# A change to a kernel

A Trainium2 kernel in Tile. Each change is traced through the code before it is run; then its result is given, and at the end why.

## The inputs

From the reference program:

~~~python
D_MODEL = 4096
BATCH = 1
SEQ = 256
DEPTH = 1
N_BRANCHES = 2
POOL_WIDTH = D_MODEL // 2
CONV_WIDTH = D_MODEL // 2
POOL_WINDOWS = (2, 4, 8, 16)
N_POOL_GROUPS = len(POOL_WINDOWS)
POOL_GROUP_DIM = POOL_WIDTH // N_POOL_GROUPS
CONV_K = 3
NORM_EPS = 1e-6
SPLIT_SIZES = (POOL_WIDTH, POOL_WIDTH, CONV_WIDTH, CONV_WIDTH, CONV_WIDTH, CONV_WIDTH,
               N_BRANCHES * D_MODEL)
PROJ_WIDTH = sum(SPLIT_SIZES)
SPLIT_POINTS = tuple(int(v) for v in np.cumsum(SPLIT_SIZES)[:-1])
kernel_name = "hybrid_pool_shortconv_gated_merge"
_drawn_inputs = setup_inputs
def setup_inputs(seed: int = 0) -> dict:
    key = jax.random.key(seed)
    ks = jax.random.split(key, 11)
    d = D_MODEL
    x = jax.random.normal(ks[0], (BATCH, SEQ, d), jnp.float32)
    norm_w = 1.0 + 0.02 * jax.random.normal(ks[1], (DEPTH, d), jnp.float32)
    w_in = jax.random.normal(ks[2], (DEPTH, d, PROJ_WIDTH), jnp.float32) * d ** -0.5
    pool_w = jax.random.normal(ks[3], (DEPTH, N_POOL_GROUPS, POOL_GROUP_DIM, POOL_GROUP_DIM), jnp.float32) * POOL_GROUP_DIM ** -0.5
    pool_scale = 1.0 + 0.1 * jax.random.normal(ks[4], (DEPTH, POOL_WIDTH), jnp.float32)
    conv_w = jax.random.normal(ks[5], (DEPTH, CONV_K, CONV_WIDTH), jnp.float32) * CONV_K ** -0.5
    conv_b = 0.02 * jax.random.normal(ks[6], (DEPTH, CONV_WIDTH), jnp.float32)
    gate_b = 0.02 * jax.random.normal(ks[7], (DEPTH, N_BRANCHES, d), jnp.float32)
    w_branch = jax.random.normal(ks[8], (DEPTH, N_BRANCHES, POOL_WIDTH, d), jnp.float32) * POOL_WIDTH ** -0.5
    w_out = jax.random.normal(ks[9], (DEPTH, d, d), jnp.float32) * d ** -0.5
    final_norm_w = 1.0 + 0.02 * jax.random.normal(ks[10], (d,), jnp.float32)
    return {"x": x, "norm_w": norm_w, "w_in": w_in, "pool_w": pool_w,
            "pool_scale": pool_scale, "conv_w": conv_w, "conv_b": conv_b,
            "gate_b": gate_b, "w_branch": w_branch, "w_out": w_out,
            "final_norm_w": final_norm_w}
def setup_inputs(seed=0):
    import zlib
    import numpy as np
    out = dict(_drawn_inputs(seed))
    spreads = {}
    factors = {'norm_w': 3.857, 'conv_b': 40.237, 'gate_b': 8.0, 'final_norm_w': 8.125, 'pool_scale': 8.0}
    for name, (base, spread) in spreads.items():
        noise = np.random.default_rng([zlib.crc32(name.encode()), seed]).standard_normal(out[name].shape)
        drawn = base * np.exp(spread * noise) if base else spread * noise
        out[name] = __import__('jax').numpy.asarray(drawn.astype(out[name].dtype))
    for name, factor in factors.items():
        out[name] = (out[name] * factor).astype(out[name].dtype)
    return out
~~~

## The kernel

This version passes the check below. Parts that the changes do not touch are left out, as marked.

~~~python
from collections import deque
from contextlib import ExitStack
import concourse.bass as bass
import concourse.tile as tile
from concourse import mybir
from concourse.masks import make_identity
from concourse._compat import with_exitstack
F32 = mybir.dt.float32
F32R = mybir.dt.float32r
BF16 = mybir.dt.bfloat16
AF = mybir.ActivationFunctionType
ALU = mybir.AluOpType
P = 128
T = 256
D = 4096
HALF = D // 2
NU = 1024
NH = 512
# ... lines 19 to 27 stand in the diff
TICK = 6
WARM, WARM_1, WARM_2 = 10, 8, 0
DIRECT_LAST = (1,)
PACE = 5
RWAIT = 10
TAIL = 3
@with_exitstack
def hybrid_block(ctx: ExitStack, tc: tile.TileContext, x, x_t, norm_t, w_first, w_in, pool_w, pool_scale,
# ... lines 36 to 40 left out
    def act(dst, src, func=AF.Copy, **kw):
        return pin(nc.scalar.activation(dst, src, func, **kw))
# ... lines 43 to 46 left out
    def add(dst, a, b):
        return tt(dst, a, b, ALU.add)
    def sub(dst, a, b):
        return tt(dst, a, b, ALU.subtract)
# ... lines 51 to 56 left out
    def move_add(dst, src):
        return pin(nc.gpsimd.dma_start(dst, src, accum_op=ALU.add))
# ... lines 59 to 61 left out
    dram = ctx.enter_context(tc.tile_pool(name="dram", bufs=1, space=bass.MemoryType.DRAM))
    def sb(name, shape, dt=F32):
        return const.tile(shape, dt, name=name)
    arena = sb("arena", [P, (4 * NP_X + 7 * NS_X + 2 * NB) * KB], F32R)
    ring = sb("ring", [P, PAGES * 4 * KB], F32R)
# ... lines 67 to 73 stand in the diff
    par_n = sb("par_n", [P, 32])
    par = sb("par", [P, 64])
# ... lines 76 to 81 stand in the diff
    y_d = dram.tile([2, 2, P, 4, 2, T], F32, name="y_d")
    m_d = dram.tile([4, P, 4, 2, T], F32, name="m_d")
    z_d = dram.tile([2, P, 2, NU], F32, name="z_d")
    o_d = dram.tile([3, P, 2, NU], F32, name="o_d")
    lower, upper = {}, {}
    def close(place):
        if place:
            place["stack"].close()
            place.clear()
    def replace_by(name, place=upper):
        close(upper)
        close(place)
        place["stack"] = stack = ExitStack()
        ctx.enter_context(stack)
        return stack.enter_context(tc.tile_pool(name=name, bufs=1))
    Y = replace_by("y", lower).tile([P, 2, NU], F32, name="Y")
    xrows = xf.rearrange("(t p) d -> p t d", p=P)
    xhome = (R, E, Y, R)
    def xc(a, b=None):
        q = flat(xhome[a // 4])[:, a % 4 * 2 * T:((b or a + 1) - 1) % 4 * 2 * T + 2 * T]
        return q if b else q.rearrange("p (k c) -> p k c", k=2)
    def load_x(a, b, queue=None):
        pin((queue or nc.sync).dma_start(xc(a, b), x_t[:, a:b].rearrange("p q k c -> p (q k c)")))
    def flat(q):
# ... lines 106 to 114 stand in the diff
        n = 9 if i < NB else 7
        o = (4 * NP_X + 7 * i + 2 * min(i, NB)) * KB
        return arena[:, o:o + n * KB].rearrange("p (a o c) -> p a o c", a=2, o=n)
    def sp_slot(i):
        o = (4 * NP_X + 7 * i + 2 * min(i, NB)) * KB
        return arena[:, o:o + 4 * KB].rearrange("p (a k t c) -> p a k t c", a=2, k=2, t=2)
    Q3, Q5, Q6, Q7, A12, A22, A11, A21 = range(8)
    class Operand:
# ... lines 123 to 130 stand in the diff
            self.pages, self.head = pages, 0
            self.used = [False] * pages
        def alloc(self, n):
            block = [(self.head + i) % self.pages for i in range(n)]
            if any(self.used[i] for i in block):
# ... lines 136 to 144 left out
    def runs(block):
        out = []
        for i, pg in enumerate(block):
            if out and out[-1][1] + out[-1][2] == pg:
                out[-1][2] += 1
            else:
                out.append([i, pg, 1])
# ... lines 152 to 155 left out
    def high(pg):
        return ring[:, 4 * KB * pg:4 * KB * pg + NH]
    def low(pg):
        return ring[:, 4 * KB * pg + NH:4 * KB * (pg + 1)]
    def split_act(block, src):
        for i, m, d in parts_of(block):
            act(d[:, :, 0], src[:, i:i + m])
    def split_sub(block, src):
        for i, m, d in parts_of(block):
            sub(d[:, :, 1], src[:, i:i + m], d[:, :, 0].bitcast(F32))
    def place_of_sum(i):
        return (E, R)[i // 2][:, i % 2].rearrange("p (i n) -> p i n", i=2)
    class Step:
        def __init__(self, unit, kind, src=None, op=None, **kw):
            self.unit, self.kind, self.src, self.op = unit, kind, src, op
# ... lines 171 to 173 left out
            self.pre, self.post, self.first = [], [], []
        def micros(self):
            r = None if self.src is None else self.raw
            def half(n):
                def f(block):
                    self.blocks[n] = block
                    q = r.rearrange("p (k n) -> p k n", k=2)[:, :, n * NH:(n + 1) * NH]
                    if self is steps[0]:
                        for k in range(2):
# ... lines 183 to 185 left out
                            sub(low(block[k]), q[:, k], high(block[k]).bitcast(F32))
                        return
                    split_act(block, q)
                    split_sub(block, q)
                return f
            if self.kind == "P":
                self.blocks = [None] * 2
                return self.pre + [(2, None, half(0)), (2, None, half(1))] + self.post
# ... lines 194 to 219 stand in the diff
                    split_act(block, R.rearrange("p t (n c) -> p (t n) c", c=NH))
                    split_sub(block, R.rearrange("p t (n c) -> p (t n) c", c=NH))
                return [(4, lambda: self.unit.flags.get("base"), parts)]
            if self.kind == "M":
                g = self.g
                e = E[:, g].rearrange("p (o c) -> p o c", o=2)
                def weights(block):
                    self.bw = block
                    q = r.rearrange("p (k n) -> p k n", k=4)
                    split_act(block, q)
                    split_sub(block, q)
                def pooled(block):
                    self.ba = block
                    split_act(block, e)
                    split_sub(block, e)
                return [(4, None, weights), (2, lambda: self.unit.flags.get(f"pooled{g}"), pooled)]
        def groups(self):
            gs = []
            if self in steps[0:2]:
                for n in range(2):
                    order = ((0, 0), (1, 0), (0, 1), (1, 1), (2, 0), (2, 1)) if self is steps[0] and n == 0 else (
                        [(i, k) for i in range(3) for k in range(2)])
                    for i, k in order:
                        for t in range(2):
                            ah, al = self.op.standing(k, t)
                            h, l = high(self.blocks[n][k]), low(self.blocks[n][k])
                            gs.append([("E", t, n), [((ah, h), (al, h), (ah, l))[i]], None])
# ... lines 247 to 276 left out
    class Unit:
        def __init__(self, name, src, seq, ops, epi, scaled=False, before=None, dst=None):
# ... lines 279 to 292 left out
            main = [st for st in self.steps if st.kind in "PS"]
# ... lines 294 to 296 left out
            for st in main:
# ... lines 298 to 302 left out
                else:
                    for b in (("F", 0, 0), ("E", 0, 0), ("E", 0, 1), ("F", 0, 1), ("F", 1, 0), ("F", 1, 1),
                              ("E", 1, 1)):
                        self.total[b] = self.total.get(b, 0) + 3
        def closed(self, *banks):
            return all(self.seen.get(b, 0) == self.total.get(b, 0) for b in banks)
    SHARED = [("F", t, n) for t in range(2) for n in range(2)]
    def bank_of(b):
        kind, t, n = b
        return PF[2 * t + n] if kind == "F" else PE[t][n]
    def shared(i):
        return PF[i]
    def evacuate(u, t, n):
        dst = E if u.s else u.dst
        kw = dict(scale=rin[:, t:t + 1]) if u.scaled else {}
        act(dst[:, t, n * NH:(n + 1) * NH], PE[t][n], **kw)
    def joins(u, early=True):
        u.flags["joined"] = True
        def q(t, n):
            return u.dst[:, t, n * NH:(n + 1) * NH]
        def first():
            act(q(0, 1), shared(0))
            add(q(1, 0), q(0, 1), shared(3))
        more = [] if u.added is None or not early else [lambda: move_add(u.dst, u.added)]
        return [first, lambda: add(q(1, 1), q(1, 0), shared(2)), lambda: sub(q(0, 0), shared(1), q(1, 0)),
                lambda: sub(q(1, 0), q(0, 0), shared(2))] + more
    def join(u):
        for f in joins(u, False):
            f()
# ... lines 332 to 337 stand in the diff
        return f
    def r_done(n=2):
        def f():
            sums_from[1] = now[0] + n
        return f
    def combine(u):
        d = u.dst
        if u.s:
            early = u.flags.get("joined")
            if not early:
                join(u)
            if u.name.startswith(('cu1', 'cz', 'pz')):
                queue.append(lambda: move_add(d, E))
                queue.extend(gap(9))
                if u.name == "cu1":
                    queue.append(e_done())
            elif u.name in ['g0_0', 'o0']:
                queue.append(lambda: [move_add(d[:, t], E[:, t]) for t in range(2)])
                if not early:
                    queue.append(lambda: [move_add(d[:, t], u.added[:, t]) for t in range(2)])
                queue.extend(gap(10 if early else 21))
                if u.name[0] == 'g':
                    queue.append(e_done())
            elif u.halves:
                if u.added is not None and early:
                    queue.extend(gap(12 if u.name[0] == 'o' else 12))
                queue.extend(halves(lambda t: add(d[:, t], d[:, t], E[:, t])))
                if u.name[0] == 'g':
                    queue.append(e_done())
                if u.added is not None and not early:
                    queue.append(lambda: move_add(d, u.added))
                    queue.extend(gap(12 if u.name[0] == 'o' else 12))
            elif u.name.startswith("b1"):
                for t in range(2):
                    add(d[:, t], d[:, t], E[:, t])
            else:
                add(d, d, E)
                if u.name[:2] == "cc":
                    queue.append(e_done())
        u.flags["base"] = True
    def transposes(src, done):
# ... lines 379 to 384 stand in the diff
                        pin(nc.tensor.transpose(shared(j)[:, i * T + t * P:i * T + (t + 1) * P],
                                                src[:, t, c:c + P], ident))
                done(j)
            items.append(f)
# ... lines 389 to 394 left out
    def chan(tile_):
        return tile_.rearrange("p a n -> p (a n)").rearrange("p (b t) -> p b t", t=T)
    def bankview(j):
        return shared(j).rearrange("p (b t) -> p b t", t=T)
    def gap(n):
        return [None] * n
    def sigmoid_mul():
        return gap(4) + [lambda: act(E, R, AF.Sigmoid)] + gap(1) + [lambda: mul(R, R, E)]
    units = []
    def make_ops(np_, ns_, p_regions, s_regions):
        ops = []
        for i in range(np_):
            r = p_regions[i]
            v = p_slot(r[1]) if r[0] == "p" else sp_slot(r[1])
            ops.append(Operand("P", v, r))
        for i in range(ns_):
            ops.append(Operand("S", s_slot(s_regions[i][1]), s_regions[i]))
        return ops
    def standing_p(o):
        return lambda k, t: (o.view[:, 0, 1 - k, t], o.view[:, 1, 1 - k, t])
    def standing_s(o, places):
        return lambda k, t: (o.view[:, 0, places[k][t]], o.view[:, 1, places[k][t]])
    x_ops = make_ops(NP_X, NS_X, [("p", i) for i in range(NP_X)], [("s", i) for i in range(NS_X)])
    ny = NP_Y[0] + NS_Y[0]
    spare = [("s", i) for i in range(NB)] + [("s", i) for i in range(NB + sum(NS_Y), NS_X)]
    pl = [("p", i) for i in range(NP_X)] + spare
    y_ops = [make_ops(NP_Y[n], NS_Y[n], pl[n * NP_Y[0]:][:NP_Y[n]],
                      [("s", NB + n * NS_Y[0] + i) for i in range(NS_Y[n])]) for n in range(2)]
    m_ops = make_ops(NP_X, NS_X, [("p", i) for i in range(NP_X)], [("s", i) for i in range(NS_X)])
    def in_place(o):
        return Operand("P", sp_slot(o.region[1]), o.region)
    y_last = [y_ops[n][:NP_Y[n]] + [in_place(o) for o in y_ops[n][NP_Y[n]:]] for n in range(2)]
    all_ops = list(dict.fromkeys(x_ops + y_ops[0] + y_ops[1] + y_last[0] + y_last[1] + m_ops))
    for o in all_ops:
        o.standing = standing_p(o)
    def direct_at(i):
        return 7 if i < NP_X + NB else 0
    for i in range(NP_X, NP_X + NS_X):
        d = direct_at(i)
# ... lines 434 to 505 stand in the diff
                seq = [(k, next(pairs_s) if k == 'S' else i) for k, i in seq]
        units.append(Unit(name, src, seq, x_ops, epi, scaled=True, **kw))
        return units[-1]
    def conv_units(c, first=False):
        base = 2 * HALF + c * NU
        def c_epi(u):
            items = gap(1) + [lambda: mul(R, R, Y)] + gap(8)
            def taps(j):
# ... lines 514 to 518 left out
                for s in (1, 2):
                    for i in range(2):
                        b = 2 * j + i
                        col = 16 * (2 - s) + 8 * c + b
                        stt(y[:, b, s:], v[:, i, 0:T - s], par[:, col:col + 1], y[:, b, s:], ALU.mult, ALU.add)
            for f in transposes(R, taps):
# ... lines 525 to 529 left out
        def z_epi(u):
            return sigmoid_mul() + [lambda: move(z_d[c], R), e_done(), r_done(RWAIT)]
        def b_epi(u):
            return [lambda: move(E, z_d[c])] + gap(6) + [lambda: mul(R, R, E), e_done()] + gap(3) + transposes(R, gate) + [
# ... lines 534 to 546 left out
    def make_bands(c):
        nonlocal sa, Y
        if c == 0:
            close(upper)
            close(lower)
            sa = replace_by("own", {}).tile([P, 8, P], F32, name="sa")
# ... lines 553 to 555 left out
            upper.update(bands=pool.tile([P, 2, T], F32R, name="bands"), edge=pool.tile([P, 2, P], F32R, name="edge"))
# ... lines 557 to 582 left out
    def band_sums(st):
        c = st.band
        for b in range(8):
            g = b // 4
            o = shared(b // 2)[:, (b % 2) * T:(b % 2 + 1) * T]
            cs = slice(b % 4 * P, (b % 4 + 1) * P)
# ... lines 589 to 602 left out
    def mix(st):
        g = st.g
        for t in range(2):
            o = shared(2 * g + t)
            for k in range(4):
                pg, at = st.ba[k // 2], slice(k % 2 * T + t * P, k % 2 * T + (t + 1) * P)
# ... lines 609 to 612 left out
        cs = slice(g * NH, (g + 1) * NH)
        for t in range(2):
            mul(R[:, t, cs], shared(2 * g + t), Y[:, t, cs])
        if g == 1:
# ... lines 617 to 619 left out
            queue.extend(gap(3) + transposes(R, copy) + [lambda: put(y_d[0, c], chan(E)), e_done(8), r_done()])
    def gate_unit(n, c, before=None):
# ... lines 622 to 624 left out
        def epi(u):
            return gap(1) + [
                lambda: act(R, R, AF.Sigmoid), lambda: move(gates_d[n, c], R), r_done(RWAIT)]
        seq = None
        u = in_unit(f"g{n}_{c}", 6 * HALF + n * D + c * NU, epi, seq=seq, before=start)
        u.halves = True
        u.added = gate_b[0, n, None, None, c * NU:(c + 1) * NU].to_broadcast([P, 2, NU])
        return u
    def branch_unit(n, c):
        def epi(u):
            if n == 0:
                return gap(2) + [lambda: mul(Y, R, Y), e_done(), r_done()]
# ... lines 637 to 639 left out
            return items + [lambda: (mul(R[:, 0], R[:, 0], E[:, 0]), add(R[:, 0], R[:, 0], Y[:, 0])), lambda: (mul(R[:, 1], R[:, 1], E[:, 1]), add(R[:, 1], R[:, 1], Y[:, 1])), e_done()] + gap(4) + pairs(
                transposes(R, copy)) + [
                lambda: c < 3 and put(m_d[c], chan(Y)), lambda: merged.update({c: now[0] + (STORED if c < 3 else 0)}), r_done()]
        def src(i):
            return wbr[n, c, i]
        direct = c == 3 and n in DIRECT_LAST
        units.append(Unit(f"b{n}_{c}", src, seq_yp if direct else seqs_y[n], y_last[n] if direct else y_ops[n], epi,
# ... lines 647 to 653 stand in the diff
            move(Y[:, 0], final_norm_w[None, cs].to_broadcast([P, NU]))
        def epi(u):
            def square():
                for t in range(2):
                    act(E[:, t], R[:, t], AF.Square, accum_out=ossq[:, t, c:c + 1])
            return gap(1) + [
# ... lines 660 to 666 stand in the diff
            units[-1].added = xrows[:, :, cs]
        return units[-1]
    def ready(o):
        o.ready = True
    def fill_p(o, src):
        return [lambda: act(o.view[:, 0], src),
                lambda: (sub(o.view[:, 1], src, o.view[:, 0].bitcast(F32)), ready(o))]
    def sums_s(q, parts):
        a12, a22, a11, a21 = parts
        sub(q[:, Q5], a21, a22)
        sub(q[:, Q6], q[:, Q5], a11)
        sub(q[:, Q7], a11, a21)
        add(q[:, Q3], a12, q[:, Q6])
    def fill_s(o, parts, groups):
        n = o.view.shape[2]
        groups = [(0, sa[:, 0:4])] + groups
        def split(part):
            for at, g in groups:
                m = min(g.shape[1], n - at)
                h = o.view[:, 0, at:at + m]
                if part == 0:
                    act(h, g[:, 0:m])
                else:
                    sub(o.view[:, 1, at:at + m], g[:, 0:m], h.bitcast(F32))
            o.ready = part == 1
        return [lambda: sums_s(sa, parts), lambda: split(0), lambda: split(1)]
    def fill_direct(o, src):
        if o.kind == "P":
            def split(part):
# ... lines 696 to 725 left out
    now, filled, units_done = [0], [0], [False]
    LANDING, STORED = 8, 7
    def pop_fill(force=False):
# ... lines 729 to 745 left out
        used = [f.st for f in fills if f.at is not None]
        st = next((q for q in stages if not any(q is u for u in used)), None)
        to_come = [f for f in fills if f.at is None and not isinstance(f, Direct) and f.ready()]
        if st is not None and to_come:
            nxt = next((f for f in to_come if f.free()), None if used else to_come[0])
            if nxt is not None:
                nxt.fetch(st)
    def later(o, src, free, ready):
        fills.append(Fill(o, src, free, ready))
    conv_units(0, first=True)
    conv_units(1)
    with_band = []
    for c in range(2):
        with_band.append(pool_units(c))
    for n_, c_ in [(n_, c_) for c_ in range(4) for n_ in range(2)]:
        gate_unit(n_, c_)
    last_x = units[-1]
# ... lines 763 to 765 left out
    last_y = units[-2], units[-1]
    for c in range(4):
        out_unit(c)
    def insert(u, c, owner):
# ... lines 770 to 784 stand in the diff
            seq[-1].closing = True
        u.steps = seq
    for c in range(2):
        i = units.index(with_band[c])
        insert(units[i + 1], c, units[i])
    steps = [s for u in units for s in u.steps]
    for u in units:
        for s in u.steps:
            s.host = u
    last = units[-1]
    assert all(s.kind == "P" for s in last.steps[-TAIL:])
    tail = last.steps[-TAIL:]
    for u in units:
        u.steps[-1].ending = True
        u.steps[0].opening = u is not units[0]
    def uses(o):
        return sum(1 for s in steps if s.op is o)
# ... lines 802 to 805 left out
    by_region = {o.region: o for o in x_ops}
    pin(nc.vector.memset(warm, 0.0))
    make_identity(nc, ident)
    pin(nc.gpsimd.memset(ones, 1.0))
    def warm_up(n):
        for _ in range(n):
            pin(nc.tensor.matmul(shared(3)[:, 0:2 * P], warm[:, 0:P], warm, start=True, stop=True))
# ... lines 813 to 816 left out
    sums_x = shared(2)[:, 0:2]
    def rstd():
        m, d = sb("mean", [P, 2]), sb("dev_x", [P, 2])
        pin(nc.vector.tensor_scalar(out=m, in0=sums_x, scalar1=1.0 / D, scalar2=EPS, op0=ALU.mult, op1=ALU.add))
# ... lines 821 to 824 left out
        stt(rin, m, 1.5, rin, ALU.add, ALU.mult)
    sq = sa.rearrange("p o c -> p (o c)")
    def square(c):
        src = xc(2 * c, 2 * c + 2)
# ... lines 829 to 836 stand in the diff
    def sum_squares():
        for t in range(2):
            pin(nc.tensor.matmul(sums_x[:, t:t + 1], sq[:, t * P:(t + 1) * P], ones[:, 0:1], start=True, stop=True))
    def diagonals():
        for t, q in enumerate((diag, std)):
            pin(nc.vector.tensor_scalar(out=q, in0=ident, scalar1=rin[:, t:t + 1], scalar2=None, op0=ALU.mult))
    def spread():
        for t, q in enumerate((diag, std)):
            pin(nc.tensor.matmul(shared(2)[:, t * P:(t + 1) * P], ones, q, start=True, stop=True))
    def spread_out():
        pin(nc.vector.tensor_copy(rbc, shared(2)[:, 0:T]))
        pin(nc.vector.reciprocal(out=std, in_=rbc[:, 0:P]))
    def col(p, k):
        return par_n[:, 2 * p + k:2 * p + k + 1]
    def x_direct(p):
        o = x_ops[p]
        b = xc(p)
        for part in range(2):
            for k in range(2):
                q = b[:, k].rearrange("p (t c) -> p t c", t=2)
                if o.kind == "P":
                    h, l = (o.view[:, a, 1 - k] for a in range(2))
                else:
                    at = (direct_at(p), A12)[k]
                    h, l = (o.view[:, a, at:at + 2] for a in range(2))
                if part == 0 and p == 0 and k == 0:
                    pin(nc.vector.tensor_scalar(out=h, in0=q, scalar1=col(p, k), scalar2=None, op0=ALU.mult))
                elif part == 0:
                    act(h, q, scale=col(p, k))
                else:
                    stt(l, q, col(p, k), h.bitcast(F32), ALU.mult, ALU.subtract)
        o.ready = True
# ... lines 869 to 882 stand in the diff
            sub(o.view[:, 1, a:b], sa[:, a:b], o.view[:, 0, a:b].bitcast(F32))
    def before(i, fn, *args):
# ... lines 885 to 894 stand in the diff
    for i, c in squares.items():
        after(i, square, c)
    before(6, load_x, 12, 16)
    before(6, load, par, conv_t)
    at(10, sum_squares)
    at(10, rstd)
    at(10, diagonals)
    at(10 + 1, spread)
    at(10 + 1, spread_out)
# ... lines 904 to 909 stand in the diff
    for i, s in enumerate(loaded):
        s.load_index = i
    state = dict(limit=0, nl=0, np=0, micros=None, prepared=0, now=0, mm=0)
    queue = deque()
    def issue_load(s):
        i = s.load_index
        r = raw[:, i % NRAW]
        if s.kind == "M":
            load(r.rearrange("p (k n) -> p k n", k=4), s.src)
        elif i == 0:
            q = r.rearrange("p (k n) -> p k n", k=2)
            load(q[:, 0, 0:NH], w_first[0, 0, 0])
            load_x(0, 1)
            for n, k in ((0, 1), (1, 0), (1, 1)):
                load(q[:, k, n * NH:(n + 1) * NH], w_first[0, n, k])
        elif i == 1:
            for n in range(2):
                load(r.rearrange("p (k n) -> p k n", k=2)[:, :, n * NH:(n + 1) * NH],
                     w_first[1, n].rearrange("k p n -> p k n"))
        elif s.slot is not None:
            load(r[:, NH:4 * NH], s.src.rearrange("p k n -> p (k n)")[:, NH:4 * NH])
        else:
# ... lines 932 to 939 stand in the diff
        while True:
            moved = False
            nl = state["nl"]
            if nl < len(loaded) and (nl < NRAW or loaded[nl - NRAW].split):
# ... lines 944 to 946 left out
                    load_x(*x_with[nl])
                moved = True
            while helped and (helped[0].prepared or helped[0].load_index < state["nl"] + LATEST):
                helped.pop(0)
# ... lines 951 to 957 stand in the diff
                    w, v = t.src.rearrange("p k n -> p (k n)"), place_of_sum(at)
                    load(v, w[:, None, 0:NH].to_broadcast([P, 2, NH]))
                    adding.append((state["nl"] + WAIT, t, v, w[:, NH:3 * NH]))
                    moved = True
            while adding and (adding[0][0] <= state["nl"] or adding[0][1].load_index < state["nl"]):
                _, t, v, w = adding.popleft()
                move_add(v.rearrange("p i n -> p (i n)"), w)
                t.added = True
                moved = True
            i = state["np"]
            if i < len(steps) and i <= state["limit"]:
                s = steps[i]
                if s.src is None or s.raw is not None:
# ... lines 971 to 980 left out
                    if not state["micros"]:
                        s.prepared = s.split = True
                        state["micros"] = None
                        state["np"] += 1
                        moved = True
# ... lines 986 to 998 stand in the diff
    sums_in = [None] * 4
    running = [None]
    def tick():
        if queue:
# ... lines 1003 to 1006 left out
    def multiply(u, st, group):
        b, mm, release = group
        ps = bank_of(b)
        for lhs, rhs in mm:
            n = u.seen.get(b, 0)
            pin(nc.tensor.matmul(ps, lhs, rhs, start=n == 0, stop=n == u.total[b] - 1))
            u.seen[b] = n + 1
        rg.release(*release or ())
        state["mm"] += len(mm)
    def after_group(u, b):
        if b[0] == "E" and u is not last:
            if u.closed(b):
                evacuate(u, *b[1:])
        while state["mm"] >= TICK:
            state["mm"] -= TICK
            tick()
        state["limit"] = state["now"] + min(AHEAD, state["now"] + 1)
# ... lines 1024 to 1026 left out
    def order_of(seq):
        return [i for _, i in seq]
    def queue_fills():
# ... lines 1030 to 1036 left out
        def from_m(o, i):
            c = i // 4
            if c < 3:
                later(o, m_d[c][:, i % 4].rearrange("p k t -> p (k t)"), place_of(o),
                      lambda: c in merged and now[0] >= merged[c])
            else:
                def src():
                    return chan(Y)[:, 2 * (i % 4):2 * (i % 4) + 2].rearrange("p k (t c) -> p k t c", t=2)
                fills.append(Direct(o, src, place_of(o), lambda: 3 in merged))
        for n in range(2):
            for i in order_of(seqs_y[n]):
                from_y(n, y_ops[n][i], i)
# ... lines 1049 to 1055 stand in the diff
            band_sums(st)
            state["mm"] += 10
            after_group(u, ("F", 0, 0))
            return
        if st.kind == "M":
            mix(st)
            state["mm"] += 24
            after_group(u, ("F", 0, 0))
            return
        for f in st.first:
# ... lines 1066 to 1072 stand in the diff
            if i == len(gs) - 1:
                st.op.left -= 1
            if st is not steps[0] or i >= len(gs) // 2 - 1:
                after_group(u, g[0])
            if st is steps[0] and i == len(gs) // 2 - 1:
                warm_up(WARM_2)
    for u in units:
        if u.name == "pu1":
# ... lines 1081 to 1086 stand in the diff
            stages.extend(in_y)
# ... lines 1088 to 1093 stand in the diff
        for st in u.steps:
            assert st.prepared, (u.name, st.kind)
            if st is u.steps[0]:
                running[0] = u
            if st is u.steps[-1]:
                running[0] = None
                assert all(t is None or t.summed for t in sums_in)
            run_step(u, st)
            state["now"] += 1
            if u is last_x and st is u.steps[12]:
                units_done[0] = True
            if u.s and not u.flags.get("joined") and st is not u.steps[-1] and u.closed(*SHARED):
                assert not queue, u.name
                queue.extend(joins(u))
            pump()
            if u is units[units.index(last_x) - 1] and st is u.steps[14]:
                queue_fills()
            if u.before and st is u.steps[len(u.steps) * 3 // 4]:
                assert not queue, u.name
                if u.name == "b0_0":
                    del stages[2:]
                    assert not any(f.st is q for f in fills for q in in_y)
                u.before()
        while queue:
# ... lines 1118 to 1133 left out
    for st in lead:
# ... lines 1135 to 1141 left out
        if not combined and last.closed(*SHARED):
            combined = True
            while queue:
# ... lines 1145 to 1148 left out
            join(last)
            queue.extend([None] * 8 + [lambda: add(R, R, E)])
            root = sb("root", [P, 1])
            queue.extend([lambda: act(root, rin[:, 0:1], AF.Sqrt)])
    while queue:
# ... lines 1154 to 1158 left out
    pre, pre_h, var_h, dev, mean = (sb(name, [P, 2]) for name in ("pre", "pre_h", "var_h", "dev", "mean_out"))
    def ts(dst, a, s1, s2, op0, op1=ALU.bypass):
        pin(nc.vector.tensor_scalar(out=dst, in0=a, scalar1=s1, scalar2=s2, op0=op0, op1=op1))
    def finish_half(t, n):
        for i in range(1 + n):
            finish_part(t, n, i)
        if n == 0:
            mul(E[:, t, 0:NH], R[:, t, 0:NH], Y[:, 0, 0:NH])
    def finish_part(t, n, i, sums=True):
        w = NH // (1 + n)
        if True:
# ... lines 1170 to 1176 stand in the diff
        part = ossq[:, t, 5:6]
        pin(nc.vector.tensor_reduce(out=q, in_=ossq[:, t:t + 1, 0:5], axis=mybir.AxisListType.X, op=ALU.add))
        ts(m, q, 1.0 / D, EPS, ALU.mult, ALU.add)
        ts(h, q, -0.5 / D, -0.5 * EPS, ALU.mult, ALU.add)
        act(s, part, AF.Sqrt, scale=1.0 / D, bias=m)
        ts(v, part, -0.5 / D, h, ALU.mult, ALU.add)
        pin(nc.vector.reciprocal(out=r, in_=s))
        ts(v, v, r, r, ALU.mult, ALU.mult)
        ts(r, v, 1.5, r, ALU.add, ALU.mult)
        for c, queue_ in ((0, nc.sync), (1, nc.scalar), (2, nc.sync), (3, nc.sync)):
            if c == 1:
                act(parked[c][:, t], parked[c][:, t], scale=r)
            elif c == 0:
                for a, b in ((0, NH // 2), (NH // 2, NU)):
# ... lines 1191 to 1196 left out
            else:
                pin(nc.vector.tensor_scalar(out=E[:, t, 0:NH], in0=E[:, t, 0:NH], scalar1=r, scalar2=None, op0=ALU.mult))
                stt(E[:, t, NH:NU], R[:, t, NH:NU], r, Y[:, 0, NH:NU], ALU.mult, ALU.mult)
            pin(queue_.dma_start(of[t * P:(t + 1) * P, c * NU:(c + 1) * NU], E[:, t] if c == 3 else parked[c][:, t]))
    for t in range(2):
        for ns in ((0, 1),) if t == 0 else ((0,), (1,)):
            for st in tail:
# ... lines 1204 to 1206 left out
                if (t, ns) == (1, (1,)) and st is tail[-1]:
                    (b, mm, _), = st.groups()
                    for i in range(2):
                        cs = slice(i * NH // 2, (i + 1) * NH // 2)
# ... lines 1211 to 1244 left out
def kernel(**inputs):
# ... lines 1246 to 1253 left out
    for name, a in _layout({n: _np.asarray(a) for n, a in inputs.items()}).items():
        a = _np.ascontiguousarray(a)
        arrays[f"in_{name}_dram"] = a
        args.append(nc.dram_tensor(f"in_{name}_dram", a.shape, _mybir.dt.from_np(a.dtype), kind="ExternalInput").ap())
    for i, (shape, dtype) in enumerate(_OUTS):
        dt = _mybir.dt.from_np(_np.dtype(dtype))
        args.append(nc.dram_tensor(f"out_{i}_dram", shape, dt, kind="ExternalOutput").ap())
# ... lines 1261 to 1264 left out
~~~

## The check

Each version is built for the chip and then run in the instruction-level simulator with its race detector on. The run must end, and the outputs must be finite and agree with the reference within bounds. A version can fail by a data race, a semaphore race, a deadlock, NaN or inf, wrong values, a read of memory that it has not written, or a refusal by the build. The simulator fills memory that was never written with NaN and refuses most reads of bytes that still belong to an earlier tile. Tile gives a tile its slot at its first write; tiles of one tag take their slots in the order in which the code first writes them, while other ready work may be reordered; a deadlock over slots is found when the kernel is built. The race detector takes semaphore waits and drains, with what follows from them, as order. Queue order serves between TensorE's matmuls and transposes, except in the row-tile case below; on another engine it does not order a compute instruction's write after an earlier compute instruction's read, whatever the distance. It also counts as data races, when nothing orders them, two engines on one PSUM bank and 32-partition quadrant, reads included; two matmuls from different row tiles of one tiling mode into one bank and quadrant; and two Pool instructions in which different Q7 cores both read or both write the same 16 partitions, the cores being counted from each operand's start partition. A wait on an engine's compute instruction covers its earlier compute instructions. Most reads of SBUF or PSUM bytes last written under another tensor's name are refused, padding included.

## Change 1, to the kernel above

~~~diff
--- before.py
+++ after.py
@@ -19,9 +19,10 @@
 EPS = 1e-6
 WINDOWS = (2, 4, 8, 16)
 KB = 256
-NP_X, NS_X = 7, 9
-NB = 2
-NP_Y, NS_Y = (6, 5), (2, 3)
+NP_X, NS_X = 6, 10
+NB = 3
+NS_Y = (2, 3)
+NP_Y = tuple(8 - n for n in NS_Y)
 PAGES = 16
 NRAW = 3
 AHEAD = 3
@@ -67,7 +68,6 @@
     raw = sb("raw", [P, NRAW, 2 * NU])
     R = sb("R", [P, 2, NU])
     E = sb("E", [P, 2, NU])
-    V = sb("V", [P, 2, NH])
     cnt = sb("cnt", [P, 2])
     ic = sb("ic", [P, 16])
     ident = sb("ident", [P, P])
@@ -76,6 +76,8 @@
     rin = sb("rin", [P, 2])
     rout = sb("rout", [P, 2])
     ossq = sb("ossq", [P, 2, 6])
+    std = sb("std", [P, P])
+    rbc = sb("rbc", [P, T])
     PE = [[psum.tile([P, NH], F32, name=f"sums{t}{n}") for n in range(2)] for t in range(2)]
     PF = [psum.tile([P, NH], F32, name=f"shared{i}") for i in range(4)]
     gates_d = dram.tile([2, 4, P, 2, NU], F32, name="gates_d")
@@ -106,9 +108,8 @@
         return q.rearrange("p o c -> p (o c)")
     op = replace_by("opening")
     sa = op.tile([P, 8, P], F32, name="sa")
-    diag, ones, std = (op.tile([P, P], F32, name=n) for n in ("diag", "ones", "std"))
-    rbc = op.tile([P, T], F32, name="rbc")
-    warm = V[:, 0, 0:P].bitcast(BF16)
+    diag, ones = (op.tile([P, P], F32, name=n) for n in ("diag", "ones"))
+    warm = sa[:, 0, 0:P].bitcast(BF16)
     def p_slot(i):
         return arena[:, 4 * KB * i:4 * KB * (i + 1)].rearrange("p (a k t c) -> p a k t c", a=2, k=2, t=2)
     def s_slot(i):
@@ -123,8 +124,14 @@
         def __init__(self, kind, view, region):
             self.kind, self.view, self.region = kind, view, region
             self.ready = False
+            self.more = None
+            self.turned = False
         def block(self, part, i):
-            return self.view[:, part, i]
+            if self.more is None:
+                return self.view[:, part, i]
+            if i in (A12, A22):
+                return self.view[:, part, 0, i - A12]
+            return self.more[:, part, min(i, 4)]
     busy = {}
     class Ring:
         def __init__(self, pages):
@@ -194,26 +201,31 @@
             if self.kind == "S":
                 q = r.rearrange("p (i n) -> p i n", i=4)
                 helped = self.slot is not None
-                v = place_of_sum(self.slot) if helped else V
-                def sums(_):
-                    add(V, q[:, 0:1].to_broadcast([P, 2, NH]), q[:, 1:3])
                 def direct(block):
                     self.bd = block
                     split_act(block, q[:, 1:4])
-                    add(q[:, 0], v[:, 0], q[:, 2])
                     split_sub(block, q[:, 1:4])
-                    add(q[:, 1], q[:, 0], q[:, 3])
+                    if helped:
+                        self.v = place_of_sum(self.slot)
+                        first = self.v[:, 0]
+                    else:
+                        add(q[:, 1], q[:, 0], q[:, 1])
+                        add(q[:, 0], q[:, 0], q[:, 2])
+                        self.v = q[:, 0:2]
+                        first = q[:, 1]
+                    add(q[:, 2], first, q[:, 2])
+                    add(q[:, 3], q[:, 2], q[:, 3])
                 def t13(block):
-                    self.b13 = block
-                    split_act(block, v)
-                    split_sub(block, v)
-                    self.summed = True
+                    self.b13 = block if helped else block[::-1]
+                    split_act(block, self.v)
+                    split_sub(block, self.v)
+                    self.summed = now[0]
                 def t24(block):
                     self.b24 = block
-                    split_act(block, q[:, 0:2])
-                    split_sub(block, q[:, 0:2])
+                    split_act(block, q[:, 2:4])
+                    split_sub(block, q[:, 2:4])
                     self.split = True
-                return self.pre + self.post + ([] if helped else [(0, None, sums)]) + [(3, lambda: not helped or self.added, direct), (2, None, t13), (2, None, t24)]
+                return self.pre + self.post + [(3, lambda: not helped or self.added, direct), (2, None, t13), (2, None, t24)]
             if self.kind == "B":
                 def parts(block):
                     self.block = block
@@ -332,6 +344,7 @@
     def halves(fn):
         return [lambda t=t: fn(t) for t in range(2)]
     sums_from = [None, None]
+    current = [None]
     def e_done(n=2):
         def f():
             sums_from[0] = now[0] + n
@@ -379,6 +392,8 @@
         items = []
         for j in range(4):
             def f(j=j):
+                at_work = current[0]
+                assert at_work.seen.get(SHARED[j], 0) in (0, at_work.total.get(SHARED[j], 0)), (at_work.name, j)
                 for i in range(2):
                     for t in range(2):
                         c = (2 * j + i) * P
@@ -434,72 +449,22 @@
         x_ops[i].standing = standing_s(x_ops[i], ((d, d + 1), (A12, A22)))
     for i in range(NP_X, NP_X + NB):
         m_ops[i].standing = standing_s(m_ops[i], ((A11, 7), (A12, A22)))
-    def sequence(np_, ns_):
-        ps, ss = list(range(np_)), list(range(np_, np_ + ns_))
-        seq = [("P", ps.pop(0)) for _ in range(np_ - max(ns_ - 1, 0) if ns_ else np_)]
-        while ss:
-            seq.append(("S", ss.pop(0)))
-            if ps:
-                seq.append(("P", ps.pop(0)))
-        return seq
-    def spread_sequence(ns_, first=1, last=1):
-        n = NP_X + NS_X
-        ps, ss = list(range(n - ns_)), list(range(n - ns_, n))
-        at = {first + (2 * i + 1) * (n - first - last) // (2 * ns_) for i in range(ns_)}
-        return [("S", ss.pop(0)) if i in at else ("P", ps.pop(0)) for i in range(n)]
-    def at_places(at):
-        n = NP_X + NS_X
-        ps, ss = list(range(n - len(at))), list(range(n - len(at), n))
-        return [("S", ss.pop(0)) if i in at else ("P", ps.pop(0)) for i in range(n)]
-    few = NS_X - NB
-    ALL = range(16)
-    LAST_FIRST = ('cc0',)
-    HELPED = {}
-    PLACES = {
-        "cc0": (2, 4, 6, 7, 10, 12, 15),
-        "cz0": (5, 7, 8, 10, 11, 13, 15),
-        "cb0": (2, 4, 5, 7, 8, 10, 12, 13, 15),
-        "cu1": (4, 5, 7, 8, 10, 11, 12, 14, 15),
-        "cc1": (2, 4, 5, 7, 8, 10, 12, 13, 15),
-        "cz1": (5, 7, 8, 10, 12, 13, 14, 15),
-        "cb1": (2, 4, 5, 7, 8, 10, 12, 13, 15),
-        "pz0": (5, 6, 8, 10, 11, 12, 14, 15),
-        "pu0": (3, 6, 7, 8, 10, 11, 13, 14),
-        "pz1": (3, 6, 8, 9, 10, 11, 12, 14, 15),
-        "pu1": (4, 5, 6, 9, 10, 12, 13, 15),
-        "g0_0": (3, 6, 8, 9, 10, 12, 14, 15),
-        "g1_0": (2, 4, 5, 7, 8, 10, 12, 13, 15),
-        "g0_1": (2, 4, 5, 7, 8, 10, 12, 13, 15),
-        "g1_1": (2, 4, 5, 7, 8, 10, 12, 13, 15),
-        "g0_2": (2, 4, 5, 7, 8, 10, 12, 13, 15),
-        "g1_2": (2, 4, 5, 7, 8, 10, 12, 13, 15),
-        "g0_3": (2, 4, 5, 7, 8, 10, 12, 13, 15),
-        "g1_3": (3, 6, 7, 9, 11, 13, 14),
-    }
-    GATE = (2, 4, 5, 7, 8, 10, 11, 13, 15)
-    def late_sequence(ns_):
-        n = NP_X + NS_X
-        ps, ss = list(range(n - ns_)), list(range(n - ns_, n))
-        seq = [("P", ps.pop(0)) for _ in range(n - 2 * ns_ + 1)]
-        while ss:
-            seq.append(("S", ss.pop(0)))
-            if ps:
-                seq.append(("P", ps.pop(0)))
-        return seq
-    seq_even = spread_sequence(NS_X)
-    seq_late = late_sequence(few)
-    seq_turned = spread_sequence(NS_X, 5)
-    seq_0 = [("P", i) for i in range(NP_X + NS_X)]
-    def by_letters(n, kinds):
-        ps, ss = iter(range(NP_Y[n])), iter(range(NP_Y[n], ny))
-        return [(k, next(ps if k == "P" else ss)) for k in kinds]
-    seqs_y = [by_letters(0, "PPPPPSPS"), by_letters(1, "PPPSPSPS")]
+    def turned(n, kinds):
+        kinds = [k for k in kinds if k in "ps"]
+        ps = iter(range(n - kinds.count("s")))
+        ss = iter(range(n - kinds.count("s"), n))
+        return [("P", next(ps)) if k == "p" else ("S", next(ss)) for k in kinds]
+    N = NP_X + NS_X
+    LAST_FIRST = ("cc0",)
+    SEQUENCES = {'cc0': 'ppspspssppspspps', 'cz0': 'pppppspsspsspsps', 'cb0': 'ppspsspsspspssps', 'cu1': 'ppppsspsspssspss', 'cc1': 'ppspsspsspspssps', 'cz1': 'pppppspsspspssss', 'cb1': 'ppspsspsspspssps', 'pz0': 'pppppsspspssspss', 'pu0': 'pppsppssspsspssp', 'pz1': 'ppbpmmppssspssspsss', 'pu1': 'ppppsssppsspssps', 'g0_0': 'ppbpmmppsspsspsspss', 'g1_0': 'ppspsspsspspssps', 'g0_1': 'ppspsspsspspssps', 'g1_1': 'ppspsspsspspssps', 'g0_2': 'ppspsspsspspssps', 'g1_2': 'ppspsspsspspssps', 'g0_3': 'ppspsspsspspssps', 'g1_3': 'pppsppsspspspssp', 'b0': 'pppppsps', 'b1': 'pppspsps', 'o0': 'ppppppsspssspsps', 'o1': 'ppspsspsspspssps', 'o2': 'ppspspsppspspsps', 'o3': 'pspssppspsspsppp'}
+    seqs_y = [turned(ny, SEQUENCES[f"b{n}"]) for n in range(2)]
+    seq_0 = [("P", i) for i in range(N)]
     seq_yp = [("P", i) for i in range(ny)]
     def in_unit(name, col, epi, seq=None, **kw):
         def src(i):
             return win[col // NU, i]
         if seq is None:
-            seq = at_places(PLACES[name])
+            seq = turned(N, SEQUENCES[name])
             if name in LAST_FIRST:
                 pairs_s = [i for k, i in seq if k == 'S']
                 pairs_s = iter(pairs_s[1:] + pairs_s[:1])
@@ -647,7 +612,6 @@
                           before=None if n else lambda: move(Y, gates_d[n, c])))
         return units[-1]
     merged = {}
-    OUT = ((6, 7, 9, 10, 11, 13, 15), (2, 4, 5, 7, 8, 10, 12, 13, 15), (2, 4, 6, 9, 11, 13, 15), (1, 3, 4, 7, 9, 10, 12))
     def out_unit(c):
         cs = slice(c * NU, (c + 1) * NU)
         def start():
@@ -660,7 +624,7 @@
                 square, e_done()] + halves(lambda t: mul(R[:, t], R[:, t], Y[:, 0])) + [lambda: move(o_d[c], R), r_done(RWAIT)]
         def src(i):
             return wout[c, i]
-        seq = at_places(OUT[c])
+        seq = turned(N, SEQUENCES[f"o{c}"])
         units.append(Unit(f"o{c}", src, seq, m_ops, epi, before=start))
         units[-1].halves = True
         if c < 3:
@@ -770,15 +734,10 @@
         main = u.steps
         b = Step(owner, "B", band=c)
         ms = [Step(owner, "M", pw[2 * c + g], g=g, c=c) for g in range(2)]
-        psteps = [s for s in main if s.kind == "P"]
-        ssteps = [s for s in main if s.kind == "S"]
-        seq = psteps[0:2] + [b] + psteps[2:3] + ms + psteps[3:5]
-        rest = psteps[5:]
-        n = len(ssteps) // (len(rest) + 1)
-        while ssteps:
-            seq += ssteps[:n] + rest[:1]
-            ssteps, rest = ssteps[n:], rest[1:]
-        seq += rest
+        more, seq = {"b": iter([b]), "m": iter(ms)}, []
+        plain = iter(main)
+        for k in SEQUENCES[u.name]:
+            seq.append(next(more[k] if k in more else plain))
         for s in main:
             s.closing = False
         if seq[-1].kind == "S":
@@ -829,8 +788,10 @@
         if c == 0:
             act(sq, src, AF.Square)
         else:
-            act(flat(V), src, AF.Square)
-            add(sq, sq, flat(V))
+            for i in range(2):
+                half = slice(i * NH, (i + 1) * NH)
+                act(shared(i), src[:, half], AF.Square)
+                add(sq[:, half], sq[:, half], shared(i))
         if c == 7:
             for n in (2 * T, T):
                 add(sq[:, 0:n], sq[:, 0:n], sq[:, n:2 * n])
@@ -869,14 +830,24 @@
     def x_sums(p):
         d = direct_at(p)
         h, l = (x_ops[p].view[:, part].bitcast(F32) for part in range(2))
-        add(sa[:, A12:A12 + 2], h[:, A12:A12 + 2], l[:, A12:A12 + 2])
-        add(sa[:, A11:A11 + 2], h[:, d:d + 2], l[:, d:d + 2])
+        if x_ops[p].kind == "P":
+            add(sa[:, A12:A12 + 4].rearrange("p (k t) c -> p k t c", k=2), h, l)
+        else:
+            add(sa[:, A12:A12 + 2], h[:, A12:A12 + 2], l[:, A12:A12 + 2])
+            add(sa[:, A11:A11 + 2], h[:, d:d + 2], l[:, d:d + 2])
         both = sa[:, A12:A12 + 4].rearrange("p (k t) c -> p k (t c)", k=2)
         mul(both, both, rbc[:, None].to_broadcast([P, 2, T]))
         sums_s(sa, [sa[:, i] for i in (A12, A22, A11, A21)])
         mul(sa[:, Q3], sa[:, Q3], std)
     def x_parts(p):
         o = x_ops[p]
+        if o.kind == "P":
+            for a, b, to in ((0, 4, 0), (A11, A21, 4)):
+                act(o.more[:, 0, to:to + b - a], sa[:, a:b])
+            for a, b, to in ((0, 4, 0), (A11, A21, 4)):
+                sub(o.more[:, 1, to:to + b - a], sa[:, a:b], o.more[:, 0, to:to + b - a].bitcast(F32))
+            return
+        o.turned = p >= NP_X + NB
         for a, b in ((0, 4), (A11, A21)):
             act(o.view[:, 0, a:b], sa[:, a:b])
         for a, b in ((0, 4), (A11, A21)):
@@ -885,10 +856,16 @@
         steps[i].pre.append((0, None, lambda _: fn(*args)))
     def after(i, fn, *args):
         steps[i].post.append((0, None, lambda _: fn(*args)))
+    MORE = (NP_X - 1, NP_X - 2)
+    def room_for_more():
+        close(upper)
+        room = replace_by("more_pairs", lower).tile([P, len(MORE), 2, 5, P], F32R, name="more")
+        for i, p in enumerate(MORE):
+            x_ops[p].more = room[:, i]
     def at(i, fn, *args):
         steps[i].first.append(lambda: fn(*args))
     squares = {2: 0, 3: 1, 4: 2, 5: 3, 6: 4, 7: 5, 8: 6, 9: 7}
-    seconds = {14: 10, 15: 11, 16: 12, 17: 13, 19: 14, 21: 15, 28: 9, 32: 8, 36: 7}
+    seconds = {14: 10, 15: 11, 16: 12, 17: 13, 19: 14, 21: 15, 28: 9, 32: 8, 36: 7, 40: 6}
     n0 = len(units[0].steps)
     for i in range(1, n0):
         before(i, x_direct, i)
@@ -904,6 +881,12 @@
     for i, p in seconds.items():
         before(i, x_sums, p)
         after(i, x_parts, p)
+    gate_0 = next(u for u in units if u.name == "g0_0").steps
+    m_at = max(i for i, s in enumerate(gate_0) if s.kind == "M")
+    gate_0[m_at + 2].first.append(room_for_more)
+    for i, p in enumerate(MORE):
+        gate_0[m_at + 3 + 3 * i].first.append(lambda p=p: x_sums(p))
+        gate_0[m_at + 4 + 3 * i].first.append(lambda p=p: x_parts(p))
     before(141, make_bands, 0)
     before(141+2, end_bands, 0)
     loaded = [s for s in steps if s.src is not None]
@@ -932,8 +915,9 @@
             load(r.rearrange("p (k n) -> p k n", k=2), s.src)
         s.raw = r
     x_with = {0: (1, 2), 1: (2, 4), 3: (4, 6), 4: (6, 8), 5: (8, 10), 6: (10, 12)}
-    LATEST = 0
-    LEAD = 3
+    LATEST = 1
+    SETTLED = 6
+    LEAD = 5
     WAIT = 1
     adding = deque()
     def pump():
@@ -951,7 +935,7 @@
             if helped and helped[0].host is running[0] and helped[0].load_index < state["nl"] + LEAD:
                 t = helped[0]
                 at = next((i for i in t.slots if sums_from[i // 2] is not None and now[0] >= sums_from[i // 2]
-                           and (sums_in[i] is None or sums_in[i].summed)), None)
+                           and (sums_in[i] is None or sums_in[i].summed and now[0] >= sums_in[i].summed + SETTLED)), None)
                 if at is not None:
                     helped.pop(0)
                     t.slot, sums_in[at] = at, t
@@ -986,13 +970,12 @@
             if not moved:
                 return
     for s in steps:
-        s.prepared = s.split = s.summed = s.added = False
+        s.prepared = s.split = s.added = False
+        s.summed = 0
         s.slot = None
     helped = []
     for u in units:
-        for k, s in enumerate(t for t in u.steps if t.kind == "S"):
-            if k in HELPED.get(u.name, ALL):
-                helped.append(s)
+        helped += [s for s in u.steps if s.kind == "S"]
         s_at = [i for i, t in enumerate(u.steps) if t.kind == "P"]
         for i, t in enumerate(u.steps):
             t.slots = (0, 2, 1, 3)[:4 if i < s_at[-1] else 1] if t.kind == "S" else ()
@@ -1049,7 +1032,7 @@
         for n in DIRECT_LAST:
             for i in range(NP_Y[n], ny):
                 from_y(n, y_last[n][i], i, lambda: all(o.ready for q in y_ops for o in q))
-        for i in order_of(at_places(OUT[0])):
+        for i in order_of(turned(N, SEQUENCES["o0"])):
             from_m(m_ops[i], i)
     def run_step(u, st):
         if st.kind == "B":
@@ -1066,7 +1049,8 @@
             f()
         while not st.op.ready:
             pop_fill(True)
-        assert st.kind != "S" or st.op.kind == "S"
+        assert st.kind != "P" or not st.op.turned, u.name
+        assert st.kind != "S" or st.op.kind == "S" or st.op.more is not None
         gs = st.groups()
         for i, g in enumerate(gs):
             multiply(u, st, g)
@@ -1081,6 +1065,8 @@
             make_bands(1)
             u.steps[2].first.append(lambda: end_bands(1))
         if u is last_x:
+            for p in MORE:
+                x_ops[p].more = None
             Y = replace_by("y_b", lower).tile([P, 2, NU], F32, name="Y")
             stages.append(replace_by("more").tile([P, 4, P], F32, name="sb"))
             in_y = [Y.rearrange("p a n -> p (a n)")[:, i * 4 * P:(i + 1) * 4 * P].rearrange("p (k c) -> p k c", k=4) for i in range(2)]
@@ -1088,6 +1074,7 @@
         if u is last:
             break
         sums_from[:] = None, None
+        current[0] = u
         if u is units[1]:
             e_done()()
             r_done()()
@@ -1170,7 +1157,7 @@
             cs = slice(n * NH + i * w, n * NH + (i + 1) * w)
             if sums:
                 add(R[:, t, cs], bank_of(("E", t, n))[:, i * w:(i + 1) * w], R[:, t, cs])
-            act(V[:, n, i * w:(i + 1) * w], R[:, t, cs], AF.Square, accum_out=ossq[:, t, 3 + n + i:4 + n + i])
+            act(flat(sa)[:, n * NH + i * w:n * NH + (i + 1) * w], R[:, t, cs], AF.Square, accum_out=ossq[:, t, 3 + n + i:4 + n + i])
     def finish(t):
         q, h, r, s, v = (a[:, t:t + 1] for a in (pre, pre_h, rout, dev, var_h))
         m = mean[:, t:t + 1]
~~~

### Trace

1. The hunks, in order.
- Constants: NP_X 7→6, NS_X 9→10, NB 2→3. NP_Y is derived from NS_Y.
- `V` (4 KiB) is removed. `std` and `rbc` move to the const pool. `warm` becomes a bf16 view of `sa[:, 0]`.
- `Operand` gains `more` and `turned`.
- S-step micros keep their sums in `raw` and turn `b13` round.
- `current` and an assertion are added in `transposes`.
- Sequences become letter strings, used by `insert`, `out_unit` and `queue_fills`.
- `square` goes through `shared(0)` and `shared(1)`.
- `x_sums` and `x_parts` gain a P branch. `room_for_more` and step 40:6 are new.
- LATEST, LEAD and SETTLED change, and `summed` becomes a tick number.
- The final Square writes into `sa`.

2. Space, in bytes per partition. Arena: (24+70+6)·1024 = 102400, formerly 97280. With ring 65536, raw 24576 and R and E 16384, the sum is 208896. Small tiles with `std` 512 and `rbc` 1024 add about 2912, giving 211808.
- Opening: Y 8192, sa 4096 and diag+ones 1024 give 225120. The old figure was about 224096.
- Bands: sa 4096, a Y of 8192, and bands+edge 3072 give about 227168.
- `more_pairs`: 2·2·5·128·4 = 10240, giving about 226144. Later Y 8192 plus `sb` 2048 is the same 10240.
The active size is 229376. The Trainium skill's SBUF page puts about 208 KiB (212992) as usable, yet the passing version already stood near 224096, so this build must reserve less. The exact limit and lines 553-582 are left out. All totals stay below 224 KiB, but a residual risk remains.

3. Regions. ny = 6+2 = 8. `spare` is s0-s2 and s8-s9, so `pl` has 6+5 = 11 entries, equal to 6+5 P operands. S regions are s3,s4 for n=0 and s5-s7 for n=1. Nothing overlaps. Arena offsets: s0-s2 take 9 units each, s3-s9 take 7, so 24+27+49 = 100, exactly the arena.

4. Do the strings match operand kinds? pz1 is ppb p mm pp sss p sss p sss: 7 P and 9 S, as the old insertion made. g0_0 is ppb p mm pp ss p ss p ss p ss: 8 and 8. cc0 has S at 2,4,6,7,10,12,15, rotated to operands 10..15,9. Operand 10 is summed at step 14 and used at 18; operand 15 at 21, used at 28; operand 9 at 28, used at 31. cz0 has 7 S (9..15). cb0 has 9 (7..15), with 7 summed at 36 and used from step 48 on. g1_3 and o3 have 7 S, so P reaches operand 8 only. That operand is s2, nine places long, with direct pair 7,8 for x and A11,7 for m. `turned` begins at 9, so the assertion holds.

5. Operand 6 is now kind S with n=9. `x_direct` writes places 7,8 and A12,A22. `x_sums(6)` at 40 reads d=7. `x_parts` writes 0..3 and A11, leaving 7,8 whole. Its standing as P survives.

6. Non-helped S sums. q1 = q0+q1, then q0 = q0+q2, so `q[:, 0:2]` is (B0+B2, B0+B1). `block[::-1]` puts B0+B1 first, the order `V` had. q2 = (B0+B1)+B2 and q3 = q2+B3, the values formerly in q0,q1. The direct splits of q1..q3 are emitted before these overwrites, and Tile orders the WAR. Helped: q0 is not loaded and not read; `first = self.v[:, 0]`. Raw is released only in `t24`. This closes.

7. Can helping deadlock? Assignment happens only while load_index > nl, because `helped` pops anything below nl+LATEST = nl+1. If nl = 20 and load_index = 21, the add is due at nl = 21, before that step's own load is counted. `direct` waits for `added`, which arrives. With LEAD 5, could E or R be taken while the previous epilogue uses them? `sums_from` is None until `e_done` or `r_done` runs, and the host must be `running[0]`. In cz and b epilogues `e_done` follows the last E use; in the mix it is `e_done(8)` after `put`. The pool epilogues are left out. DMA against compute is ordered by Tile in any case. `summed` would be falsy only at tick 0, and S steps begin at step 18.

8. `warm`: 128 fp32 columns viewed as 256 bf16, zeroed by the VectorE memset under the tensor name `sa`. `square(0)` is prepared with step 2, once limit reaches 3 at now = 1. The visible late warm-up is WARM_2 = 0, at step 0. `act(sq, ...)` then writes all 1024 columns, so no foreign bytes remain.

9. `square`: ScalarE writes [P,512] fp32 into one bank, and VectorE reads it as its only PSUM input. Both are legal under the PSUM page's access rules. Is bank 0 or 1 in use? Unit 0 is all P and uses PE banks; warm-up uses shared(3) and the sums shared(2). The two engines on one bank are serialised by Tile's bank tracking. Step 16 starts after the last square at 9.

10. `x_sums` for a P operand: view index k'=0 holds k=1, that is A12,A22, because `standing_p` uses 1-k. `sa[A12:A12+4]` receives A12,A22,A11,A21 in that order. `more` places 0..3 hold Q3..Q7 and place 4 holds A11; `block` maps A12,A22 to `view[:, part, 0, 0..1]` and A11 = 6 to 4. A21 would also map to 4, but a seven-place slot has no A21 either, so S never reads it for x. `rbc` and `std` are read here after the opening pool is gone, which is why they moved; both tiles live in const and nothing later rewrites them.

11. `room_for_more` runs at g0_0 step 7, as m_at = 5. It closes bands (last read at the B step) and Y. The Y reads in `mix` are emitted at steps 4 and 5; the queued copies use R and E. The gates' visible epilogue uses R only, and Y is recreated at the start of last_x before b units move into it. Lines 622-624 (`start`) are left out. The sums at steps 8 and 11 and parts at 9 and 12 fall on S or P steps below 19, so `first` runs. `sa` is the "own" tile, its band work done. The counted strings start S no lower than operand 7, so `more` is hardly needed; `more = None` at last_x is harmless with S from 9.

12. The `transposes` assertion: mix at step 5 gives 4 ticks, then two P steps give about 4 each, so gap(3) plus four transposes are issued before the first S group at step 8. Elsewhere strings match the old places, and queue lengths and TICK are unchanged. A transpose inside an open F group would already have spoilt old results, since it clears the bank's bits. For `last`, current is o2, whose banks are closed.

13. End: `flat(sa)` is 1024 wide and slices are 0:512, 512:768, 768:1024. These are write-only scratch with separate accum columns, and the fills that staged in `sa` are over.

14. Weighing. No printed line leads to a fault. The riskiest new access is `more_pairs` taking Y's bytes in g0_0, closed by `mul(R[:, t, cs], shared(2 * g + t), Y[:, t, cs])` being the last visible Y read before the new Y at last_x. Space is second. The forecast is a pass.

Verdict before the run: it passes the check (chance of passing: 82 in 100).

### Result

The version passed the check.

## Why change 1 passed

A near version was refused by the build:

~~~text
AssertionError: matmul output partition dimension mismatch: expected 1 (lhsT free dimension), but got 128
  line 1246, in kernel: hybrid_block(tc, *args)
  line 1085, in hybrid_block: run_step(u, st)
  line 1053, in run_step: multiply(u, st, g)
  line 993, in multiply: pin(nc.tensor.matmul(ps, lhs, rhs, start=n == 0, stop=n == u.total[b] - 1))
~~~

From that version to this one:

~~~diff
--- before.py
+++ after.py
@@ -21,5 +21,5 @@
 KB = 256
 NP_X, NS_X = 6, 10
-NB = 2
+NB = 3
 NS_Y = (2, 3)
 NP_Y = tuple(8 - n for n in NS_Y)
@@ -126,4 +126,5 @@
             self.ready = False
             self.more = None
+            self.turned = False
         def block(self, part, i):
             if self.more is None:
@@ -847,4 +848,5 @@
                 sub(o.more[:, 1, to:to + b - a], sa[:, a:b], o.more[:, 0, to:to + b - a].bitcast(F32))
             return
+        o.turned = p >= NP_X + NB
         for a, b in ((0, 4), (A11, A21)):
             act(o.view[:, 0, a:b], sa[:, a:b])
@@ -1048,4 +1050,5 @@
         while not st.op.ready:
             pop_fill(True)
+        assert st.kind != "P" or not st.op.turned, u.name
         assert st.kind != "S" or st.op.kind == "S" or st.op.more is not None
         gs = st.groups()
~~~

The easiest place to break is operand 8, which lies in the third S region, s2. `NP_X` falls to 6, while several strings, `o0` among them, keep 7 S letters. `turned` therefore gives P steps operands 0 to 8. Operand 8 must still have a P layout in `x_ops` and `m_ops`, although `make_ops` gives it kind S from region s2.

`NB = 3` provides this. `n = 9 if i < NB else 7` makes s2 nine places long. `direct_at(8)` is 7, so the x pair lies in places 7 and 8, clear of what `x_parts` writes (0 to 3 and A11). The `m_ops` loop over `range(NP_X, NP_X + NB)` gives operand 8 `standing_s` with `((A11, 7), (A12, A22))`.

With `NB = 2` that loop stops at 7, so operand 8 keeps `standing_p`. On a seven-place view `[P, a, o, c]`, `o.view[:, 0, 1 - k, t]` picks one column. That is the message's lhsT free dimension of 1 against an output of 128 partitions. The message names no unit; o0, the first to use `m_ops`, is likely.

`NB = 2` would also give x operand 8 the pair 0, 1, which `x_parts(8)` overwrites at step 32, before cz0 reads it as P at step 46. That would give wrong values with no shape error (not run). The deciding rule, that lhsT's free size must equal the output's partitions, is in the message.

On a chip. No chip run of this version is shown, and a pass in the simulator leaves that open.

The trace in hindsight. The forecast was right. Step 4 decided it: it counted 7 S letters, found that P reaches operand 8, and named s2 as "nine places long, with direct pair 7,8 for x and A11,7 for m". Step 3's arena sum of 100 units and step 5's account of operand 6 support it. Step 14 ranked `more_pairs` and space as the riskiest places, while the near version broke at operand 8. The result settles step 2's doubt: the pools fit the build's limit. Steps 2, 7 and 11 leaned on left-out lines: the bands pool, the pool epilogues and `start`. The result shows that nothing in them fails the check.

To carry over. When counts of operand kinds change, work out the highest operand index that each sequence uses as P, and check that its slot length and `standing` function fit that use in every operand set.
